# A change to a kernel

A Trainium2 kernel in Tile for eight cores. Each change is traced through the code before it is run; then its result is given, and at the end why.

## The inputs

From the reference program:

~~~python
D_MODEL = 1024
BATCH = 1
SEQ = 256
DEPTH = 2
N_A_LAYERS = DEPTH // 2
N_B_LAYERS = DEPTH - N_A_LAYERS
HEAD_DIM = 64
SB_HEADS = D_MODEL // HEAD_DIM
NSA_HEADS = D_MODEL // HEAD_DIM
NSA_KV_HEADS = 4
NSA_GROUP = NSA_HEADS // NSA_KV_HEADS
N_BRANCHES = 3
ROPE_DIMS = HEAD_DIM // 4
ROPE_THETA = 500000.0
D_FF = -(-8 * D_MODEL // (3 * 256)) * 256
Q_BLOCK = 128
SEL_Q_BLOCK = 64
CMP_BLOCK = 32
CMP_STRIDE = 16
CMP_HIDDEN = 4 * HEAD_DIM
SEL_BLOCK = 64
N_SEL = 8
N_LOCAL_SEL = 2
WINDOW = 512
EPS = 1e-6
NEG = -1e30
FORCE = 1e4
kernel_name = 'hybrid_stickbreak_nsa_yoco'
_drawn_inputs = setup_float32
def setup_float32(seed: int = 0) -> dict:
    key = jax.random.key(0)
    ks = jax.random.split(key, 22)
    f32 = jnp.float32
    def dense(k, shape):
        return jax.random.normal(k, shape, f32) * shape[-2] ** -0.5
    def gain(k, shape):
        return 1.0 + 0.02 * jax.random.normal(k, shape, f32)
    H, G, Dh = NSA_HEADS, NSA_KV_HEADS, HEAD_DIM
    return {
        'x': jax.random.normal(ks[0], (BATCH, SEQ, D_MODEL), f32),
        'ffn1_norm': gain(ks[1], (DEPTH, D_MODEL)),
        'ffn1_w_in': dense(ks[2], (DEPTH, D_MODEL, 2 * D_FF)),
        'ffn1_w_out': dense(ks[3], (DEPTH, D_FF, D_MODEL)),
        'mix_norm': gain(ks[4], (DEPTH, D_MODEL)),
        'ffn2_norm': gain(ks[5], (DEPTH, D_MODEL)),
        'ffn2_w_in': dense(ks[6], (DEPTH, D_MODEL, 2 * D_FF)),
        'ffn2_w_out': dense(ks[7], (DEPTH, D_FF, D_MODEL)),
        'sb_w_qkv': dense(ks[8], (N_A_LAYERS, D_MODEL, 3 * SB_HEADS * Dh)),
        'sb_w_out': dense(ks[9], (N_A_LAYERS, SB_HEADS * Dh, D_MODEL)),
        'kv_norm': gain(ks[10], (D_MODEL,)),
        'nsa_w_kv': dense(ks[11], (D_MODEL, 2 * N_BRANCHES * G * Dh)),
        'nsa_k_norm': gain(ks[12], (N_BRANCHES, Dh)),
        'cmp_pos_k': 0.1 * jax.random.normal(ks[13], (CMP_BLOCK, Dh), f32),
        'cmp_pos_v': 0.1 * jax.random.normal(ks[14], (CMP_BLOCK, Dh), f32),
        'cmp_k_w1': dense(ks[15], (CMP_BLOCK * Dh, CMP_HIDDEN)),
        'cmp_k_w2': dense(ks[16], (CMP_HIDDEN, Dh)),
        'cmp_v_w1': dense(ks[17], (CMP_BLOCK * Dh, CMP_HIDDEN)),
        'cmp_v_w2': dense(ks[18], (CMP_HIDDEN, Dh)),
        'nsa_w_in': dense(ks[19], (N_B_LAYERS, D_MODEL, H * Dh + N_BRANCHES * H)),
        'nsa_q_norm': gain(ks[20], (N_B_LAYERS, Dh)),
        'nsa_w_out': dense(ks[21], (N_B_LAYERS, H * Dh, D_MODEL)),
    }
def setup_float32(seed=0):
    import zlib
    import numpy as np
    out = dict(_drawn_inputs(seed))
    spreads = {}
    factors = {'ffn1_norm': 4.698,
     'mix_norm': 4.026,
     'ffn2_norm': 5.656,
     'kv_norm': 8.0,
     'nsa_k_norm': 8.0,
     'cmp_pos_k': 8.0,
     'cmp_pos_v': 23.049,
     'nsa_q_norm': 8.0}
    for name, (base, spread) in spreads.items():
        noise = np.random.default_rng([zlib.crc32(name.encode()), seed]).standard_normal(out[name].shape)
        drawn = base * np.exp(spread * noise) if base else spread * noise
        out[name] = __import__('jax').numpy.asarray(drawn.astype(out[name].dtype))
    for name, factor in factors.items():
        out[name] = (out[name] * factor).astype(out[name].dtype)
    return out
def setup_inputs():
    return {k: jnp.asarray(v).astype(jnp.bfloat16) for k, v in setup_float32(0).items()}
~~~

## The kernel

This version passes the check below. Parts that the changes do not touch are left out, as marked.

~~~python
import numpy as np
import concourse.bass as bass
from concourse import mybir
F32 = mybir.dt.float32
F16 = mybir.dt.float16
BF = mybir.dt.bfloat16
ALU = mybir.AluOpType
ACTF = mybir.ActivationFunctionType
AX = mybir.AxisListType
EPS = 1e-6
NEG = -1e30
T = 128
# ... lines 13 to 17 left out
def _tables():
    inv = (np.float32(500000.0) ** (-np.arange(0, 16, 2, dtype=np.float32) / np.float32(16))).astype(np.float32)
    p = np.arange(128)
    tab = np.zeros((128, 242), np.float32)
    for i, pos in enumerate((p, p + 128, p * 16 + 31)):
        ang = pos.astype(np.float32)[:, None] * inv[None, :]
        c, s = np.cos(ang), np.sin(ang)
        tab[:, 64 * i:64 * i + 64] = 1.0
        tab[:, 64 * i:64 * i + 16] = np.concatenate([c, c], axis=1)
        tab[:, 192 + 16 * i:208 + 16 * i] = np.concatenate([-s, s], axis=1)
    tab[:, 240] = (p >= 31) * 0.5
    tab[:, 241] = 0.5
    msk = np.zeros((128, 128 * 2 + 32), np.float32)
    t = p[:, None]
    s = p[None, :]
    msk[:, 0:128] = np.where(s >= t, NEG, 0.0)
    msk[:, 128:256] = np.where(s > t, NEG, 0.0)
    c = np.arange(16)[None, :]
    for k in range(2):
        ok = (16 * c + 31 <= t + 128 * k) & (c < 15)
        msk[:, 256 + 16 * k:272 + 16 * k] = np.where(ok, 0.0, NEG)
    return tab, msk
class _PT:
    def __init__(self, make, shape, dt):
        self.make, self.shape, self.dt, self.tile = make, shape, dt, None
        self.users = 0
        self.perm = False
    @property
    def t(self):
        if self.tile is None:
            self.tile = self.make(self.shape, self.dt)
        return self.tile
class _Plan:
    LAT = {"PE": 195, "DVE": 130, "ACT": 140, "POOL": 75, "LINK": 420, "EXT": 0}
    def __init__(self):
        self.ops, self.lastw, self.readers = [], {}, {}
        self.ch = 0
    def op(self, eng, dur, fn, r=(), w=(), lead=0):
        i = len(self.ops)
        bank = lambda k: k[0] if isinstance(k, tuple) and isinstance(k[0], _PT) else k
        r, w = list(dict.fromkeys(map(bank, r))), list(dict.fromkeys(map(bank, w)))
        preds, banks = set(), set()
        for k in r:
            if k in self.lastw:
                preds.add(self.lastw[k])
            rd = self.readers.setdefault(k, [])
            if isinstance(k, _PT):
                preds.update(x for x in rd if self.ops[x]["eng"] != eng)
            rd.append(i)
        for k in w:
            if k in self.lastw:
                preds.add(self.lastw[k])
            preds.update(x for x in self.readers.get(k, ()) if x != i)
            self.lastw[k] = i
            self.readers[k] = []
        for k in tuple(r) + tuple(w):
            if isinstance(k, _PT) and not k.perm:
                banks.add(k)
        for b in banks:
            b.users += 1
        self.ops.append(dict(eng=eng, dur=dur, fn=fn, preds=preds, banks=banks, lead=lead, ch=self.ch, w=[str(x)[-40:] for x in w]))
    def schedule(self, prio, nbanks, window):
# ... lines 80 to 90 left out
        while True:
# ... lines 92 to 117 left out
            for x in succ[i]:
                lat = (0 if eng == "PE" else 65) if ops[x]["eng"] == eng else self.LAT[eng]
# ... lines 120 to 127 left out
    def emit(self, nbanks, filler=None):
# ... lines 129 to 138 left out
        rng = np.random.default_rng(7)
        base = np.array(rank)
        first = np.array([o["ch"] == 0 for o in ops]) * 1.0
# ... lines 142 to 157 left out
        for est, i in order:
            if ops[i]["eng"] == "PE":
# ... lines 160 to 166 left out
def kernel(tc, ins, outs):
# ... lines 168 to 172 left out
    mb = np.concatenate([msk_np, np.eye(128, dtype=np.float32)], axis=1).astype(ml_dtypes.bfloat16)
    msk_d = nc.inline_tensor(mb, name="k_msk")
    id16_d = nc.inline_tensor(np.eye(128).astype(np.float16), name="k_id16")
    G = [list(range(8))]
    from contextlib import ExitStack
    with ExitStack() as es:
        W = es.enter_context(tc.sbuf_pool(name="w", bufs=1))
        R = es.enter_context(tc.sbuf_pool(name="recv", bufs=1))
        PS = es.enter_context(tc.psum_pool(name="ps", bufs=7))
# ... lines 182 to 184 left out
        def mkps(shape, dt):
            return PS.tile(shape, dt, name="ps", tag="ps")
        def ps(shape, dt=F32):
            return _PT(mkps, shape, dt)
        temps = {}
        def tmp(name, shape, dt):
            if name not in temps:
                temps[name] = W.tile(shape, dt, name=name)
            return temps[name]
        def D(n, k=1.04):
            return 70 + k * n
        def A(n, extra=0):
            return 55 + 0.84 * n + extra
        def M(passes, cols):
            return passes * max(30, cols * 0.515)
# ... lines 200 to 248 left out
        id16 = W.tile([128, 128], F16, name="id16")
        idbf = W.tile([128, 128], BF, name="idbf")
        gA_rows = W.tile([8, 128], BF, name="gA_rows")
        gO_rows = W.tile([8, 128], BF, name="gO_rows")
        msk = W.tile([128, 288], BF, name="msk")
# ... lines 254 to 257 left out
        load(act, idbf[:], msk_d[:, 288:416], "idbf", 0)
        load(act, gA_rows[:], ins["ffn1_norm"][0].rearrange("(k p) -> k p", p=128), "gA_rows", 0)
        load(act, id16[:], id16_d[:, :], "id16", 0)
# ... lines 261 to 267 left out
        def load_in(L, name, l):
            if L != "B1":
                wtile(L, "win")
            src = ins[name][l].rearrange("(k p) f -> p k f", p=128)
# ... lines 272 to 275 left out
        def load_out(L, name, l):
            if L != "B1":
                wtile(L, "wout")
            src = ins[name][l]
# ... lines 280 to 309 left out
        for dst, src in ((0, 2), (1, 4), (2, 3), (3, 5), (4, 0), (5, 1)):
# ... lines 311 to 314 left out
        gq = W.tile([128, 1, 64], BF, name="gq")
        small(gq[:], ins["nsa_q_norm"][:, :].partition_broadcast(128), "gq")
        w1, w2 = {}, {}
        posin = W.tile([32, 2, 2, 64], BF, name="posin")
        for i, s in enumerate("kv"):
            w1[s] = W.tile([128, 16, 256], BF, name="w1" + s)
            src = ins[f"cmp_{s}_w1"].rearrange("(j p) f -> p j f", p=128)
            for q in range(4):
                load(sp, w1[s][:, 4 * q:4 * q + 4, :], src[:, 4 * q:4 * q + 4, :], "w1" + s if q == 3 else None, 0.8)
            w2[s] = W.tile([128, 2, 64], BF, name="w2" + s)
# ... lines 325 to 354 left out
        def bcast(dst, src, tsrc, tdst, us, after=None, **kw):
            def go():
                s = next(semit)
                inc = cc.remote_dma_broadcast_einops(dst, src(), remote_sem=s, **kw)
# ... lines 359 to 373 left out
        op("DVE", 100, lambda: dve.tensor_copy(out=idf[:], in_=idbf[:]), r=["idbf"], w=["idf"])
        m2, rcol = {}, {}
        hA0 = [W.tile([128, 8, T], F16, name=f"hA0{c}") for c in range(2)]
        def a0_in(c):
            plan.ch = c
            pt = [ps([128, 4, T], BF), ps([128, 4, T], BF)]
            for q in range(2):
                def tr(q=q):
                    for k in range(4 * q, 4 * q + 4):
                        pe.transpose(pt[q].t[:, k % 4, :], xn_in[:, c, k * 128:(k + 1) * 128], idbf[:])
                op("PE", M(4, 105), tr, r=[f"x{c}", "idbf"], w=[(pt[q], 0)])
            op("DVE", D(512), lambda: dve.tensor_tensor(out=hA0[c][:, 0:4, :], in0=pt[0].t[:], in1=gA[:, 0:4].unsqueeze(2).to_broadcast([128, 4, T]), op=ALU.mult),
               r=[(pt[0], 0), "gA"], w=[("hA0", c, 0)])
            def second():
                for k in range(4):
                    act.activation(out=hA0[c][:, 4 + k, :], in_=pt[1].t[:, k, :], func=ACTF.Copy, scale=gA[:, 4 + k:5 + k])
            if c == 0:
                op("ACT", 4 * A(T, 93), second, r=[(pt[1], 0), "gA"], w=[("hA0", c, 1)])
            else:
                op("DVE", D(512), lambda: dve.tensor_tensor(out=hA0[c][:, 4:8, :], in0=pt[1].t[:], in1=gA[:, 4:8].unsqueeze(2).to_broadcast([128, 4, T]), op=ALU.mult),
                   r=[(pt[1], 0), "gA"], w=[("hA0", c, 1)])
# ... lines 395 to 397 left out
            op("ACT", A(1024, 90), lambda: act.activation(out=junk[:].rearrange("p k t -> p (k t)"), in_=xn_in[:, c, :], func=ACTF.Square, scale=1.0 / 16, accum_out=ms[:]), r=[f"x{c}"], w=[("ms", c)] + [("y", c, q) for q in range(2)])
            op("DVE", D(1), lambda: dve.tensor_scalar(out=m2["A0", c][:], in0=ms[:], scalar1=4 * EPS, scalar2=None, op0=ALU.add), r=[("ms", c)], w=[("m2", "A0", c)])
        def setup2():
            pg2 = ps([128, 8], BF)
            op("PE", 60, lambda: pe.transpose(pg2.t[:], gO_rows[:], idbf[0:8, 0:8]), r=["gO_rows", "idbf"], w=[(pg2, 0)])
            op("ACT", 80, lambda: act.copy(out=gO[:], in_=pg2.t[:]), r=[(pg2, 0)], w=["gO"])
        def stat(L, c):
            if L != "A0":
                m2[L, c] = tmp(f"m2{L}{c}", [128, 1], F32)
                op("DVE", D(8), lambda: dve.reduce_sum(out=m2[L, c][:], in_=ssx[L, c][:, :, 0], axis=AX.X), r=[("ssx", L, c)], w=[("m2", L, c)])
# ... lines 408 to 413 left out
        def ffn_in(L, c):
            plan.ch = c
            src = hA0[c] if L == "A0" else hgx[L, c]
# ... lines 417 to 419 left out
            pa, pb0, pb1 = ps([128, FF]), ps([128, 256]), ps([128, 96])
# ... lines 421 to 423 left out
            def mm(ks, p, o, n):
                for k in ks:
                    pe.matmul(p.t[:], lhsT=src[:, k, :], rhs=win[L][:, k, o:o + n], start=k == 0, stop=k == 7)
            parts = [(0, pa, 0, FF), (1, pb0, FF, 256), (1, pb1, FF + 256, 96)]
            if L == "A0":
                for j in range(2):
                    for q in range(4):
                        for jj, p, o, n in parts:
                            if jj == j:
                                op("PE", M(2, n), lambda q=q, p=p, o=o, n=n: mm((2 * q, 2 * q + 1), p, o, n), r=[("hA0", c, q // 2), ("win", L, j, q)], w=[(p, 0)])
            else:
                for j, p, o, n in parts:
                    op("PE", M(8, n), lambda p=p, o=o, n=n: mm(range(8), p, o, n), r=[("hgx", L, c), ("win", L, j)], w=[(p, 0)])
            op("ACT", A(FF, 93), lambda: act.activation(out=u[:], in_=pa.t[:], func=ACTF.Tanh, scale=rh[:]), r=[(pa, 0), ("rc", L, c)], w=[("th", c)])
            op("DVE", D(FF), lambda: dve.scalar_tensor_tensor(out=u[:], in0=u[:], scalar=1.0, in1=pa.t[:], op0=ALU.add, op1=ALU.mult), r=[("th", c), (pa, 0)], w=[("u", c)])
            pt = [ps([128, 2, T], F16), ps([128, T], F16)]
            for i, (p, o, n) in enumerate(((pb0, 0, 256), (pb1, 256, 96))):
                op("DVE", D(n), lambda p=p, o=o, n=n: dve.scalar_tensor_tensor(out=hd[:, o:o + n], in0=p.t[:], scalar=r2[:], in1=u[:, o:o + n], op0=ALU.mult, op1=ALU.mult),
                   r=[(p, 0), ("u", c), ("r2", c)], w=[("hd", c, i)])
            def tr0():
                for f in range(2):
                    pe.transpose(pt[0].t[:, f, :], hd[:, f * 128:(f + 1) * 128], id16[:])
            op("PE", M(2, T), tr0, r=[("hd", c, 0), "id16"], w=[(pt[0], 0)])
            op("PE", M(1, T), lambda: pe.transpose(pt[1].t[0:96, :], hd[:, 256:FF], id16[:]), r=[("hd", c, 1), "id16"], w=[(pt[1], 0)])
            op("ACT", A(256), lambda: act.copy(out=hdT[:, 0:2, :], in_=pt[0].t[:]), r=[(pt[0], 0)], w=[("hdT", c, 0)])
            op("DVE", D(T), lambda: dve.tensor_copy(out=hdT[0:96, 2, :], in_=pt[1].t[0:96, :]), r=[(pt[1], 0)], w=[("hdT", c, 1)])
            return hdT
        def y_copy(L, c, y, py):
            for q in range(2):
                src = lambda q=q: py[q].t[:]
                if q == 1:
                    op("ACT", A(512), lambda q=q, src=src: names.__setitem__(("y", L, c), act.copy(out=y[:, 4 * q:4 * q + 4, :], in_=src())), r=[(py[q], 0)], w=[("y", c, q)])
                else:
                    op("DVE", D(512), lambda q=q, src=src: dve.tensor_copy(out=y[:, 4 * q:4 * q + 4, :], in_=src()), r=[(py[q], 0)], w=[("y", c, q)])
# ... lines 458 to 463 left out
        def ffn_out(L, c, hd):
            plan.ch = c
            py = [ps([128, 4, T]), ps([128, 4, T])]
            hr = [("hdT", c, f) for f in range(2)] + [("wout", L)]
            if L == "B1":
                for n in range(2):
# ... lines 470 to 473 left out
                    op("PE", M(3, 512), mm, r=hr, w=[(py[n], i) for i in range(4)])
            else:
                for m in range(8):
# ... lines 477 to 480 left out
                    op("PE", M(3, T), mm, r=hr, w=[(py[m // 4], m % 4)])
            y_copy(L, c, tmp(f"y{c}", [128, 8, T], F16), py)
        def proj_out(L, c, w, wt, oT):
            plan.ch = c
            py = [ps([128, 4, T]), ps([128, 4, T])]
            for m in range(8):
                op("PE", M(1, T), lambda m=m: pe.matmul(py[m // 4].t[:, m % 4, :], lhsT=w[:, m * 128:(m + 1) * 128], rhs=oT[:], start=True, stop=True),
                   r=[("oT", c), wt], w=[(py[m // 4], m % 4)])
            y_copy(L, c, tmp(f"y{c}", [128, 8, T], F16), py)
        def upd(L, c):
            plan.ch = c
            N = NEXT[L]
            tg = ("trig", "a2a", L, c)
            pu = ps([128, T]) if N == "F" else hps[c]
            pv = (lambda: pu.t[:]) if N == "F" else (lambda: hv(c))
            if L == "A0":
                op("PE", M(1, T), lambda: pe.matmul(pv(), lhsT=xo_in[:, c, :], rhs=idbf[:], start=c == 0, stop=False, skip_group_check=True), r=["xo", "idbf", tg], w=[(pu, 0)])
            elif N == "F":
                op("PE", M(4, T), lambda: pe.matmul(pv(), lhsT=h[c][:], rhs=idf[:], start=True, stop=False), r=[("h", c), "idf", tg], w=[(pu, 0)])
            def sm():
                for k in range(8):
                    pe.matmul(pv(), lhsT=id16[:], rhs=a2a[L, c][:, k, :], start=False, stop=k == 7, skip_group_check=N != "F")
            op("PE", M(8, T), sm, r=[("a2a", L, c), "id16"], w=[(pu, 0)])
            if N == "F":
                pay = tmp(f"payF{c}", [128, T], BF)
                op("DVE", D(T), lambda: dve.tensor_copy(out=pay[:], in_=pv()), r=[(pu, 0)], w=[("payF", c)])
# ... lines 507 to 510 left out
            op("DVE", D(T), lambda: names.__setitem__(("pay", N, c), dve.tensor_scalar(out=pay[:], in0=pv(), scalar1=gO[:, g:g + 1], scalar2=None, op0=ALU.mult)),
# ... lines 512 to 514 left out
            op("ACT", A(T), lambda: act.activation(out=sq[:], in_=pv(), func=ACTF.Square), r=[(pu, 0)], w=[("sq", c)])
            pss = ps([128, 2])
            if N == "B1":
                op("DVE", D(T), lambda: dve.tensor_copy(out=h[c][:], in_=pv()), r=[(pu, 0)], w=[("h", c)])
            op("PE", 40, lambda: pe.matmul(pss.t[:], lhsT=sq[:], rhs=ones_bf[:, 0:2], start=True, stop=True), r=[("sq", c)], w=[(pss, 0)])
            ss = tmp(f"ss{c}", [128, 1], F32)
            k4 = 4.0 if N in ("B0", "A1", "B1") else 1.0
            op("ACT", A(1), lambda: names.__setitem__(("ss", N, c), act.activation(out=ss[:], in_=pss.t[:, 0:1], func=ACTF.Copy, scale=k4, bias=k4 * EPS / 8)), r=[(pss, 0)], w=[("ss", c)])
            bcast(ssx[N, c][:], lambda: ss[:], ("ss", c), ("ssx", N, c), 20, repeat="R p c -> S p R c")
            if N == "A1":
                pk = tmp(f"pk{c}", [128, T], F16)
                op("ACT", A(T, 93), lambda: act.activation(out=pk[:], in_=pv(), func=ACTF.Copy, scale=gO[:, GI["K"]:GI["K"] + 1]), r=[(pu, 0), "gO"], w=[("pk", c)])
# ... lines 527 to 532 left out
        def sb(c):
            plan.ch = c
            S = (c + 1) * T
            src = hgx["S", c]
            st = [("hgx", "S", c)]
            rc = rstd("S", c)
            pkv, pqq, pkT = ps([128, 256]), ps([128, T]), ps([128, T], F16)
            def mkv():
                for k in range(8):
                    pe.matmul(pkv.t[:], lhsT=src[:, k, :], rhs=wqkv[:, k, 128:384], start=k == 0, stop=k == 7)
            op("PE", M(8, 256), mkv, r=st + [("wqkv", 1), ("wqkv", 2)], w=[(pkv, 0)])
            def mq():
                for k in range(8):
                    pe.matmul(pqq.t[:], lhsT=wqkv[:, k, 0:128], rhs=src[:, k, :], start=k == 0, stop=k == 7)
            op("PE", M(8, T), mq, r=st + [("wqkv", 0)], w=[(pqq, 0)])
            kn = tmp(f"kn{c}", [128, 128], F16)
            op("DVE", D(T), lambda: dve.tensor_scalar(out=kn[:], in0=pkv.t[:, 0:128], scalar1=rc[:], scalar2=None, op0=ALU.mult), r=[(pkv, 0), ("rc", "S", c)], w=[("kn", c)])
            op("PE", M(1, T), lambda: pe.transpose(pkT.t[:], kn[:], id16[:]), r=[("kn", c), "id16"], w=[(pkT, 0)])
            qT = tmp(f"qT{c}", [128, T], F16)
            op("ACT", A(T), lambda: act.mul(out=qT[:], in_=pqq.t[:], mul=0.125), r=[(pqq, 0)], w=[("qT", c)])
            rh = tmp(f"rh{c}", [128, 1], F32)
            op("DVE", D(1), lambda: dve.tensor_scalar(out=rh[:], in0=rc[:], scalar1=0.5, scalar2=None, op0=ALU.mult), r=[("rc", "S", c)], w=[("rh", c)])
            for hh in range(2):
                sl = slice(hh * 64, hh * 64 + 64)
                op("DVE", D(T), lambda hh=hh, sl=sl: dve.tensor_copy(out=skz[sl, hh, c * T:(c + 1) * T], in_=pkT.t[sl, :]),
                   r=[(pkT, 0)], w=[("skz", c, hh)])
            for hh in range(2):
                op("ACT", A(64, 93), lambda hh=hh: act.activation(out=svz[c][:, hh, hh * 64:hh * 64 + 64], in_=pkv.t[:, 128 + hh * 64:192 + hh * 64], func=ACTF.Copy, scale=rc[:]),
# ... lines 561 to 569 left out
            po = ps([128, T])
            for hh in range(2):
                pz = ps([128, S])
                pw = ps([128, c + 1, T], F16)
                def zz(hh=hh, pz=pz):
                    pe.matmul(pz.t[:], lhsT=qT[:], rhs=skz[:, hh, 0:S], start=True, stop=False)
                    pe.matmul(pz.t[:, c * T:S], lhsT=idbf[:], rhs=msk[:, 0:128], start=False, stop=True)
                op("PE", M(1, S + T), zz, r=[("qT", c), "idbf", "msk"] + [("skz", x, hh) for x in range(c + 1)], w=[(pz, 0)])
                op("ACT", A(S, 93), lambda hh=hh, pz=pz: act.activation(out=e[:, hh, :], in_=pz.t[:], func=ACTF.Tanh, scale=rh[:]), r=[(pz, 0), ("rh", c)], w=[("e", c, hh)])
                op("DVE", D(S, .55), lambda hh=hh: dve.tensor_scalar(out=p[:, hh, :], in0=e[:, hh, :], scalar1=-0.5, scalar2=0.5, op0=ALU.mult, op1=ALU.add), r=[("e", c, hh)], w=[("p", c, hh)])
                op("DVE", D(S, 2.1), lambda hh=hh: dve.tensor_tensor_scan(out=sx[:, hh, 0:S][:, ::-1], data0=p[:, hh, :][:, ::-1], data1=p[:, hh, :][:, ::-1], initial=1.0, op0=ALU.mult, op1=ALU.bypass),
                   r=[("p", c, hh)], w=[("sx", c, hh)])
                op("DVE", D(S), lambda hh=hh: dve.tensor_tensor(out=w[:, hh, :], in0=sx[:, hh, 1:S + 1], in1=sx[:, hh, 0:S], op=ALU.subtract), r=[("sx", c, hh)], w=[("w", c, hh)])
                def tr(hh=hh, pw=pw):
                    for b in range(c + 1):
                        pe.transpose(pw.t[:, b, :], w[:, hh, b * T:(b + 1) * T], id16[:])
                op("PE", M(c + 1, T), tr, r=[("w", c, hh), "id16"], w=[(pw, 0)])
                op("ACT", A(S), lambda hh=hh, pw=pw: act.copy(out=wT[:, hh], in_=pw.t[:]), r=[(pw, 0)], w=[("wT", c, hh)])
                def oo(hh=hh):
                    for b in range(c + 1):
                        pe.matmul(po.t[:], lhsT=svz[b][:, hh, :], rhs=wT[:, hh, b, :], start=hh == 0 and b == 0, stop=hh == 1 and b == c)
                op("PE", M(c + 1, T), oo, r=[("wT", c, hh)] + [("svz", x, hh) for x in range(c + 1)], w=[(po, 0)])
            op("ACT", A(T), lambda: act.copy(out=oT[:], in_=po.t[:]), r=[(po, 0)], w=[("oT", c)])
            proj_out("S", c, wsbo, "wsbo", oT)
        rA, rB = {}, {}
        def setup_rope():
            def one(key, P, B, gain, ti, tok):
                rA[key] = W.tile([128, B, 64], F32, name=f"rA{key}")
                rB[key] = W.tile([128, B, 16], F32, name=f"rB{key}")
                cx = tab[0:P, 64 * ti:64 * ti + 64].unsqueeze(1).to_broadcast([P, B, 64])
                op("DVE", D(64 * B), lambda: dve.tensor_tensor(out=rA[key][0:P], in0=gain, in1=cx, op=ALU.mult), r=["tab", tok], w=[("rA", key)])
                for i in range(2):
# ... lines 602 to 644 stand in the diff
        def setup_pos():
            for i, s in enumerate("kv"):
                pp = ps([128, 32], BF)
                op("PE", 40, lambda i=i, pp=pp: pe.transpose(pp.t[:], posin[:, i, :, :].rearrange("p a b -> p (a b)"), idbf[0:32, 0:32]), r=["pos" + s, "idbf"], w=[(pp, 0)])
                x2_write(s, lambda pp=pp: pp.t[:], (pp, 0), 0, 32, "pos")
        def setup_wqg():
            op("DVE", D(48), lambda: dve.tensor_copy(out=wq[:, :, 128:134].rearrange("p k (b h) -> p k b h", b=3),
                                                     in_=wg[:].rearrange("p k (b h) -> p k b h", b=3)[:, :, :, bass.ds(pidv * 2, 2)]), r=["wg"], w=["wqg"])
        def kv(c):
            plan.ch = c
            src = hgx["K", c]
            pk = ps([128, 384])
            def mm():
                for k in range(8):
                    pe.matmul(pk.t[:], lhsT=src[:, k, :], rhs=wkv[:, k, :], start=k == 0, stop=k == 7)
            op("PE", M(8, 384), mm, r=[("hgx", "K", c), "wkv"], w=[(pk, 0)])
            rc = rcol["A1", c]
            rt = ("rc", "A1", c)
            kc = tmp(f"kc{c}", [128, 256], F32)
            op("ACT", A(128), lambda: act.copy(out=kc[:, 0:128], in_=pk.t[:, 0:128]), r=[(pk, 0)], w=[("kc", c, 0)])
            op("ACT", A(128), lambda: act.copy(out=kc[:, 128:256], in_=pk.t[:, 256:384]), r=[(pk, 0)], w=[("kc", c, 1)])
            un, ssq = rope_pre(f"k{c}", ("k", c), 128, 2, lambda: kc[:, 0:128].rearrange("p (b d) -> p b d", b=2), ("kc", c, 0), f"k{c}")
            ak = tmp(f"ak{c}", [128, 2], F32)
            op("DVE", D(2), lambda: dve.scalar_tensor_tensor(out=ssq[:, 1:3], in0=m2["A1", c][:].to_broadcast([128, 2]), scalar=EPS / 4, in1=ssq[:, 1:3], op0=ALU.mult, op1=ALU.add),
               r=[("ssq", ("k", c), 0), ("ssq", ("k", c), 1), ("m2", "A1", c)], w=[("sse", "k", c)])
            op("POOL", 680, lambda: pool_e.tensor_tensor(out=ak[:], in0=ssq[:, 1:3], in1=nhalf[:, 0:2], op=ALU.pow), r=[("sse", "k", c)], w=[("ak", c)])
            op("ACT", A(128, 93), lambda: act.activation(out=nvz[c][:, :, 64:128], in_=pk.t[:, 128:256].rearrange("p (b d) -> p b d", b=2), func=ACTF.Copy, scale=rc[:]), r=[(pk, 0), rt], w=[("nvz", c)])
# ... lines 672 to 689 stand in the diff
            b0 = 0 if c == 0 else 7
            nb = 7 if c == 0 else 8
            nn = b0 + nb
            for s in "kv":
                ph = ps([128, 2, 7, n])
                xt = [("X2", s, i, k) for i in range(2) for k in (("pos", 0) if c == 0 else (0, 1))]
                for m in range(2):
                    def mm(s=s, m=m, ph=ph):
                        for j in range(16):
                            rhs = X2[s][:, st + 2 * j:st + 2 * j + 16 * (n - 1) + 1:16].unsqueeze(1).to_broadcast([128, 7, n])
                            pe.matmul(ph.t[:, m], lhsT=w1[s][:, j, m * 128:(m + 1) * 128], rhs=rhs, start=j == 0, stop=j == 15)
                    op("PE", M(16, 9), mm, r=xt + ["w1" + s], w=[(ph, m)])
                pht = [(ph, 0), (ph, 1)]
                if c == 0:
                    op("DVE", D(2), lambda s=s, ph=ph: dve.tensor_copy(out=cbias[s][:], in_=ph.t[:, :, 0, 0]), r=pht, w=[("cb", s)])
                xh = tmp("xh" + s, [128, 2, 8], F32)
                th = tmp("cth" + s, [128, 2, 8], F32)
                for m in range(2):
                    op("DVE", D(8), lambda s=s, m=m, ph=ph, xh=xh: dve.tensor_scalar(out=xh[:, m, 0:nb], in0=ph.t[:, m, 0, o:o + nb], scalar1=cbias[s][:, m:m + 1], scalar2=0.5, op0=ALU.add, op1=ALU.mult),
                       r=[(ph, m), ("cb", s)], w=[("xh", s, m)])
                op("ACT", A(16), lambda xh=xh, th=th: act.activation(out=th[:, :, 0:nb], in_=xh[:, :, 0:nb], func=ACTF.Tanh), r=[("xh", s, 0), ("xh", s, 1)], w=[("cth", s)])
                op("DVE", D(16), lambda s=s, xh=xh, th=th: dve.scalar_tensor_tensor(out=hcmp[s][:, :, b0:b0 + nb], in0=th[:, :, 0:nb], scalar=1.0, in1=xh[:, :, 0:nb], op0=ALU.add, op1=ALU.mult),
                   r=[("cth", s), ("xh", s, 0), ("xh", s, 1)], w=[("hcmp", s)])
            pcs = [ps([128, 64]), ps([128, 64])]
# ... lines 714 to 720 stand in the diff
            op("ACT", A(64), lambda: act.copy(out=kcc[0:nn, :], in_=pcs[0].t[0:nn, :]), r=[(pcs[0], 0)], w=["kcc"])
            un, ssq = rope_pre("c", "c", nn, 1, lambda: kcc[0:nn, :].unsqueeze(1), "kcc", "c")
# ... lines 723 to 733 stand in the diff
            src = hgx["N", c]
            pq = ps([128, 134])
            def mm():
                for k in range(8):
# ... lines 738 to 804 stand in the diff
                    def tr(hh=hh, b=b, pw=pw):
# ... lines 806 to 812 stand in the diff
                    op("DVE", D(hf * T), lambda hh=hh, pw=pw: dve.tensor_copy(out=wT[:, hh * hf:(hh + 1) * hf, :], in_=pw.t[:]), r=[(pw, 0), (pw, 1)], w=[("nwT", c, hh)])
                else:
                    op("ACT", A(hf * T), lambda hh=hh, pw=pw: act.copy(out=wT[:, hh * hf:(hh + 1) * hf, :], in_=pw.t[:]), r=[(pw, 0), (pw, 1)], w=[("nwT", c, hh)])
                op("ACT", A(T), lambda hh=hh, pwc=pwc: act.copy(out=wTc[:, hh], in_=pwc.t[:]), r=[(pwc, 0)], w=[("nwTc", c, hh)])
                def oo(hh=hh):
                    o = 64 * (1 - hh)
                    n = 0
                    for b in range(2):
                        for k in range(c + 1):
                            pe.matmul(po.t[:], lhsT=nvz[k][:, b, o:o + 128], rhs=wT[:, hh * hf + b * (c + 1) + k, :], start=hh == 0 and n == 0, stop=False)
                            n += 1
                    pe.matmul(po.t[:], lhsT=vcz[c][:, o:o + 128], rhs=wTc[:, hh, :], start=False, stop=hh == 1)
                op("PE", M(hf + 1, T), oo, r=[("nwT", c, hh), ("nwTc", c, hh), ("vcz", c)] + [("nvz", x) for x in range(c + 1)], w=[(po, 0)])
            op("ACT", A(T), lambda: act.copy(out=oT[:], in_=po.t[:]), r=[(po, 0)], w=[("oT", c)])
# ... lines 827 to 834 left out
        for a_ in deferred:
            small(*a_)
# ... lines 837 to 864 left out
        kv(0)
# ... lines 866 to 869 left out
        kv(1)
# ... lines 871 to 886 left out
        warm = PS.tile([128, 256], F32, name="warm", tag="ps")
# ... lines 888 to 890 left out
~~~

## The check

Each version is built for the chip and then run in the instruction-level simulator with its race detector on. The run must end, and the outputs must be finite and agree with the reference within bounds. A version can fail by a data race, a semaphore race, a deadlock, NaN or inf, wrong values, a read of memory that it has not written, or a refusal by the build. The simulator fills memory that was never written with NaN and refuses most reads of bytes that still belong to an earlier tile. Tile gives a tile its slot at its first write; tiles of one tag take their slots in the order in which the code first writes them, while other ready work may be reordered; a deadlock over slots is found when the kernel is built.

## Change 1, to the kernel above

~~~diff
--- before.py
+++ after.py
@@ -602,43 +602,48 @@
                     sx_ = tab[0:P, 192 + 16 * ti + 8 * i:200 + 16 * ti + 8 * i].unsqueeze(1).to_broadcast([P, B, 8])
                     op("DVE", D(8 * B), lambda i=i, sx_=sx_: dve.tensor_tensor(out=rB[key][0:P, :, 8 * i:8 * i + 8], in0=gain[:, :, 8 - 8 * i:16 - 8 * i], in1=sx_, op=ALU.mult),
                        r=["tab", tok], w=[("rB", key, i)])
+            op("DVE", D(64), lambda: dve.tensor_scalar(out=gq[:], in0=gq[:], scalar1=1.0 / 64, scalar2=None, op0=ALU.mult), r=["gq"], w=["gqs"])
             for c in range(2):
                 one(f"k{c}", 128, 2, gk[:, 1:3, :], c, "gk")
-                one(f"q{c}", 128, 1, gq[:, 0:1, :], c, "gq")
+                one(f"q{c}", 128, 1, gq[:, 0:1, :], c, "gqs")
             one("c", 16, 1, gk[0:16, 0:1, :], 2, "gk")
-        def rope_pre(key, tk, P, B, src, stok, pc_name):
+        def rope_pre(key, tk, P, B, src, stok, pc_name, sqs=0.125, dt=F32):
             ssq = tmp(f"ssq{pc_name}", [128, 3], F32)
             jk = tmp(f"jk{pc_name}", [128, 64], F16)
-            un = tmp(f"un{pc_name}", [128, 2, 64], F32)
+            un = tmp(f"un{pc_name}", [128, 2, 64], dt)
             tt = tmp(f"tt{pc_name}", [128, 2, 16], F32)
             a_, b_ = rA[key], rB[key]
             bb = b_.shape[1]
             def bc(ap, n, B_):
                 return ap if bb == B_ else ap.to_broadcast([P, B_, n])
+            op("DVE", D(64 * B), lambda: dve.tensor_tensor(out=un[0:P, 0:B, :], in0=src(), in1=bc(a_[0:P], 64, B), op=ALU.mult), r=[stok, ("rA", key)], w=[("un", tk)])
+            half = lambda ap: ap.rearrange("p b (i d) -> p b i d", i=2)
+            op("DVE", D(16 * B), lambda: dve.tensor_tensor(out=half(tt[0:P, 0:B, :]), in0=half(src()[:, :, 0:16])[:, :, ::-1, :], in1=half(bc(b_[0:P], 16, B)), op=ALU.mult),
+               r=[stok, ("rB", key, 0), ("rB", key, 1)], w=[("tt", tk, 0)])
+            op("DVE", D(16 * B), lambda: dve.tensor_tensor(out=un[0:P, 0:B, 0:16], in0=un[0:P, 0:B, 0:16], in1=tt[0:P, 0:B, :], op=ALU.add), r=[("tt", tk, 0), ("un", tk)], w=[("un", tk)])
             for b in range(B):
-                op("ACT", A(64, 93), lambda b=b: act.activation(out=jk[0:P, :], in_=src()[:, b, :], func=ACTF.Square, scale=0.125, accum_out=ssq[0:P, 1 + b:2 + b]), r=[stok], w=[("ssq", tk, b)])
-            op("DVE", D(64 * B), lambda: dve.tensor_tensor(out=un[0:P, 0:B, :], in0=src(), in1=bc(a_[0:P], 64, B), op=ALU.mult), r=[stok, ("rA", key)], w=[("un", tk)])
-            for i in range(2):
-                op("DVE", D(8 * B), lambda i=i: dve.tensor_tensor(out=tt[0:P, 0:B, 8 * i:8 * i + 8], in0=src()[:, :, 8 - 8 * i:16 - 8 * i], in1=bc(b_[0:P, :, 8 * i:8 * i + 8], 8, B), op=ALU.mult),
-                   r=[stok, ("rB", key, i)], w=[("tt", tk, i)])
-            op("DVE", D(16 * B), lambda: dve.tensor_tensor(out=un[0:P, 0:B, 0:16], in0=un[0:P, 0:B, 0:16], in1=tt[0:P, 0:B, :], op=ALU.add), r=[("tt", tk, 0), ("tt", tk, 1), ("un", tk)], w=[("un", tk)])
+                op("ACT", A(64, 130), lambda b=b: act.activation(out=jk[0:P, :], in_=src()[:, b, :], func=ACTF.Square, scale=sqs, accum_out=ssq[0:P, 1 + b:2 + b]), r=[stok], w=[("ssq", tk, b)])
             return un, ssq
-        nkz = W.tile([128, 2, 256], F16, name="nkz")
+        nkz = W.tile([128, 2, 2, 256], F16, name="nkz")
         dve.memset(nkz[:], 0.0)
         nvz = [W.tile([128, 2, 192], F16, name=f"nvz{c}") for c in range(2)]
         for c in range(2):
             dve.memset(nvz[c][:], 0.0)
         X2 = {s: W.tile([128, 32 + 256], F16, name="X2" + s) for s in "kv"}
-        hcmp = {s: W.tile([128, 2, 16], F16, name="hcmp" + s) for s in "kv"}
+        hcmp = {s: W.tile([128, 2, 128], F16, name="hcmp" + s) for s in "kv"}
         for s in "kv":
             dve.memset(X2[s][:], 0.0)
             dve.memset(hcmp[s][:], 0.0)
         cbias = {s: W.tile([128, 2], F32, name="cbias" + s) for s in "kv"}
-        kcz = [W.tile([128, 16], F16, name=f"kcz{c}") for c in range(2)]
-        vcz = [W.tile([16, 192], F16, name=f"vcz{c}") for c in range(2)]
+        kcz = [W.tile([128, 2, 16], F16, name=f"kcz{c}") for c in range(2)]
+        vcz = [W.tile([128, 192], F16, name=f"vcz{c}") for c in range(2)]
+        kcr = W.tile([128, 128], F16, name="kcr")
+        dve.memset(kcr[:], 0.0)
+        prcs = [W.tile([128, 2, 128], F16, name=f"nprc{c}") for c in range(2)]
         for c in range(2):
             dve.memset(kcz[c][:], 0.0)
             dve.memset(vcz[c][:], 0.0)
+            dve.memset(prcs[c][:], 0.0)
         def x2_write(s, src, stok, col, n, tok):
             op("ACT", A(n), lambda: act.copy(out=X2[s][0:64, col:col + n], in_=src()[0:64, :]), r=[stok], w=[("X2", s, 0, tok)])
             op("ACT", A(n), lambda: act.copy(out=X2[s][64:128, col - 1 if col else 0:col + n - 1], in_=src()[64:128, (0 if col else 1):]), r=[stok], w=[("X2", s, 1, tok)])
@@ -672,18 +677,20 @@
             cd = tmp(f"cd{c}", [128, 2, 2, 64], F16)
             op("DVE", D(256), lambda: dve.tensor_scalar(out=cd[:], in0=kc[:, 128:256].rearrange("p (b d) -> p b d", b=2).unsqueeze(2).to_broadcast([128, 2, 2, 64]),
                                                         scalar1=rc[:], scalar2=2.0, op0=ALU.mult, op1=ALU.mult), r=[("kc", c, 1), rt], w=[("cd", c)])
-            kr = tmp(f"kr{c}", [128, 2, 64], F16)
+            kr = tmp(f"kr{c}", [128, 2, 2, 64], F16)
             for b in range(2):
-                op("DVE", D(64), lambda b=b: dve.tensor_scalar(out=kr[:, b, :], in0=un[:, b, :], scalar1=ak[:, b:b + 1], scalar2=None, op0=ALU.mult), r=[("un", ("k", c)), ("ak", c)], w=[("kr", c, b)])
-            pt = ps([128, T], F16)
+                op("DVE", D(128), lambda b=b: dve.tensor_scalar(out=kr[:, b], in0=un[:, b:b + 1, :].to_broadcast([128, 2, 64]), scalar1=ak[:, b:b + 1], scalar2=None, op0=ALU.mult), r=[("un", ("k", c)), ("ak", c)], w=[("kr", c, b)])
+            pt = ps([128, 2, T], F16)
             ptc = ps([128, 2, T], F16)
             for i in range(2):
                 op("PE", M(1, T), lambda i=i: pe.transpose(ptc.t[:, i, :], cd[:, i].rearrange("p a d -> p (a d)"), id16[:]), r=[("cd", c), "id16"], w=[(ptc, i)])
-            op("PE", M(1, T), lambda: pe.transpose(pt.t[:], kr[:].rearrange("p b d -> p (b d)"), id16[:]), r=[("kr", c, 0), ("kr", c, 1), "id16"], w=[(pt, 0)])
+            for b in range(2):
+                op("PE", M(1, T), lambda b=b: pe.transpose(pt.t[:, b, :], kr[:, b].rearrange("p a d -> p (a d)"), id16[:]), r=[("kr", c, b), "id16"], w=[(pt, b)])
             for i, s in enumerate("kv"):
                 x2_write(s, lambda i=i: ptc.t[:, i, :], (ptc, i), 32 + c * T, T, c)
-            op("DVE", D(T), lambda: dve.tensor_copy(out=nkz[0:64, 0, c * T:(c + 1) * T], in_=pt.t[0:64, :]), r=[(pt, 0)], w=[("nkz", c, 0)])
-            op("DVE", D(T), lambda: dve.tensor_copy(out=nkz[64:128, 1, c * T:(c + 1) * T], in_=pt.t[64:128, :]), r=[(pt, 0)], w=[("nkz", c, 1)])
+            for hh in range(2):
+                sl = slice(64 * hh, 64 * hh + 64)
+                op("DVE", D(256), lambda hh=hh, sl=sl: dve.tensor_copy(out=nkz[sl, hh, :, c * T:(c + 1) * T], in_=pt.t[sl, :, :]), r=[(pt, 0), (pt, 1)], w=[("nkz", c, hh)])
         def cmp(c):
             plan.ch = c
             st, n, o = (0, 9, 2) if c == 0 else (9 * 16, 8, 0)
@@ -714,7 +721,7 @@
             for i, s in enumerate("kv"):
                 def mm2(i=i, s=s):
                     for m in range(2):
-                        pe.matmul(pcs[i].t[0:nn, :], lhsT=hcmp[s][:, m, 0:nn], rhs=w2[s][:, m, :], start=m == 0, stop=m == 1)
+                        pe.matmul(pcs[i].t[:], lhsT=hcmp[s][:, m, :], rhs=w2[s][:, m, :], start=m == 0, stop=m == 1)
                 op("PE", M(2, 64), mm2, r=[("hcmp", s), "w2" + s], w=[(pcs[i], 0)])
             op("ACT", A(64), lambda: act.copy(out=vcz[c][0:nn, 64:128], in_=pcs[1].t[0:nn, :]), r=[(pcs[1], 0)], w=[("vcz", c)])
             kcc = tmp("kcc", [16, 64], F32)
@@ -723,11 +730,12 @@
             ak = tmp("akc", [128, 1], F32)
             op("DVE", D(1), lambda: dve.tensor_scalar(out=ssq[0:nn, 1:2], in0=ssq[0:nn, 1:2], scalar1=EPS, scalar2=None, op0=ALU.add), r=[("ssq", "c", 0)], w=["ssec"])
             op("POOL", 520, lambda: pool_e.tensor_tensor(out=ak[0:nn], in0=ssq[0:nn, 1:2], in1=nhalf[0:nn, 0:1], op=ALU.pow), r=["ssec"], w=["akc"])
-            kr = tmp("kcr", [16, 64], F16)
-            op("DVE", D(64), lambda: dve.tensor_scalar(out=kr[0:nn, :], in0=un[0:nn, 0, :], scalar1=ak[0:nn, :], scalar2=None, op0=ALU.mult), r=[("un", "c"), "akc"], w=["kcr"])
-            pt = ps([64, 16], F16)
-            op("PE", 40, lambda: pe.transpose(pt.t[:, 0:nn], kr[0:nn, :], id16[0:nn, 0:nn]), r=["kcr", "id16"], w=[(pt, 0)])
-            op("ACT", A(16), lambda: act.copy(out=kcz[c][0:64, 0:nn], in_=pt.t[:, 0:nn]), r=[(pt, 0)], w=[("kcz", c)])
+            kr = kcr
+            op("DVE", D(128), lambda: dve.tensor_scalar(out=kr[0:nn, :].rearrange("p (a d) -> p a d", a=2), in0=un[0:nn, 0:1, :].to_broadcast([nn, 2, 64]), scalar1=ak[0:nn, :], scalar2=None, op0=ALU.mult), r=[("un", "c"), "akc"], w=["kcr"])
+            pt = ps([128, T], F16)
+            op("PE", M(1, T), lambda: pe.transpose(pt.t[:], kr[:], id16[:]), r=["kcr", "id16"], w=[(pt, 0)])
+            for hh in range(2):
+                op("ACT", A(16), lambda sl=slice(64 * hh, 64 * hh + 64), hh=hh: act.copy(out=kcz[c][sl, hh, 0:nn], in_=pt.t[sl, 0:nn]), r=[(pt, 0)], w=[("kcz", c, hh)])
         def nsa(c):
             plan.ch = c
             S = (c + 1) * T
@@ -738,67 +746,58 @@
                     pe.matmul(pq.t[:], lhsT=src[:, k, :], rhs=wq[:, k, :], start=k == 0, stop=k == 7)
             op("PE", M(8, 134), mm, r=[("hgx", "N", c), "wq", "wqg"], w=[(pq, 0)])
             stat("N", c)
-            qf = tmp(f"qf{c}", [128, 134], F32)
-            op("ACT", A(134), lambda: act.copy(out=qf[:], in_=pq.t[:]), r=[(pq, 0)], w=[("qf", c)])
-            un, ssq = rope_pre(f"q{c}", ("q", c), 128, 2, lambda: qf[:, 0:128].rearrange("p (b d) -> p b d", b=2), ("qf", c), f"q{c}")
+            un, ssq = rope_pre(f"q{c}", ("q", c), 128, 2, lambda: pq.t[:, 0:128].rearrange("p (b d) -> p b d", b=2), (pq, 0), f"q{c}", 1.0 / 64, F16)
+            qf = tmp(f"qf{c}", [128, 6], F32)
+            op("ACT", A(6), lambda: act.copy(out=qf[:], in_=pq.t[:, 128:134]), r=[(pq, 0)], w=[("qf", c)])
             ak = tmp(f"aq{c}", [128, 3], F32)
             m_ = m2["N", c]
-            op("DVE", D(2), lambda: dve.scalar_tensor_tensor(out=ssq[:, 1:3], in0=m_[:].to_broadcast([128, 2]), scalar=EPS, in1=ssq[:, 1:3], op0=ALU.mult, op1=ALU.add),
+            op("DVE", D(2), lambda: dve.scalar_tensor_tensor(out=ssq[:, 1:3], in0=m_[:].to_broadcast([128, 2]), scalar=EPS / 64, in1=ssq[:, 1:3], op0=ALU.mult, op1=ALU.add),
                r=[("ssq", ("q", c), 0), ("ssq", ("q", c), 1), ("m2", "N", c)], w=[("sse", "q", c)])
             op("POOL", 680, lambda: pool_e.tensor_tensor(out=ak[:, 1:3], in0=ssq[:, 1:3], in1=nhalf[:, 0:2], op=ALU.pow), r=[("sse", "q", c)], w=[("aq", c)])
             op("POOL", 520, lambda: pool_e.tensor_tensor(out=ak[:, 0:1], in0=m_[:], in1=nhalf[:, 0:1], op=ALU.pow), r=[("m2", "N", c)], w=[("rcN", c)])
             g = tmp(f"gt{c}", [128, 3, 2], F32)
             gl = tmp(f"gl{c}", [128, 6], F32)
-            op("DVE", D(6), lambda: dve.tensor_scalar(out=gl[:], in0=qf[:, 128:134], scalar1=ak[:, 0:1], scalar2=0.5, op0=ALU.mult, op1=ALU.mult), r=[("qf", c), ("rcN", c)], w=[("gl", c)])
+            op("DVE", D(6), lambda: dve.tensor_scalar(out=gl[:], in0=qf[:], scalar1=ak[:, 0:1], scalar2=0.5, op0=ALU.mult, op1=ALU.mult), r=[("qf", c), ("rcN", c)], w=[("gl", c)])
             op("ACT", A(6), lambda: act.activation(out=g[:].rearrange("p b h -> p (b h)"), in_=gl[:], func=ACTF.Tanh), r=[("gl", c)], w=[("g", c)])
             op("DVE", D(2), lambda: dve.tensor_scalar(out=g[:, 0, :], in0=g[:, 0, :], scalar1=1.0, scalar2=tab[:, 240 + c:241 + c], op0=ALU.add, op1=ALU.mult), r=[("g", c), "tab"], w=[("g0", c)])
             op("DVE", D(4), lambda: dve.tensor_scalar(out=g[:, 1:3, :], in0=g[:, 1:3, :], scalar1=1.0, scalar2=None, op0=ALU.add), r=[("g", c)], w=[("g1", c)])
-            qr = tmp(f"qr{c}", [128, 2, 2, 64], F16)
-            qd = tmp(f"qd{c}", [128, 2, T], F16)
-            pt = [ps([128, T], F16), ps([128, T], F16)]
+            qd = tmp(f"qd{c}", [128, T], F16)
+            pt = ps([128, T], F16)
             mx = tmp(f"mx{c}", [128, 2, 3], F32)
             sm = tmp(f"sm{c}", [128, 2, 3], F32)
             pr = tmp(f"att{c}", [128, 4 * S], F16)[:].rearrange("p (h b s) -> p h b s", h=2, b=2)
-            prc = tmp(f"nprc{c}", [128, 2, 16], F16)
+            prc = prcs[c]
             wT = tmp(f"nwT{c}", [128, 4 * (c + 1), T], F16)
-            wTc = tmp(f"nwTc{c}", [16, 2, T], F16)
+            wTc = tmp(f"nwTc{c}", [128, 2, T], F16)
             oT = tmp(f"oT{c}", [128, T], F16)
             po = ps([128, T])
-            for hh in range(2):
-                if hh == 0:
-                    op("DVE", D(128), lambda hh=hh: dve.tensor_scalar(out=qr[:, hh], in0=un[:, hh:hh + 1, :].to_broadcast([128, 2, 64]), scalar1=ak[:, 1 + hh:2 + hh], scalar2=None, op0=ALU.mult), r=[("un", ("q", c)), ("aq", c)], w=[("qr", c, hh)])
-                else:
-                    op("ACT", A(128, 93), lambda hh=hh: act.activation(out=qr[:, hh], in_=un[:, hh:hh + 1, :].to_broadcast([128, 2, 64]), func=ACTF.Copy, scale=ak[:, 1 + hh:2 + hh]), r=[("un", ("q", c)), ("aq", c)], w=[("qr", c, hh)])
-                op("PE", M(1, T), lambda hh=hh: pe.transpose(pt[hh].t[:], qr[:, hh].rearrange("p a d -> p (a d)"), id16[:]), r=[("qr", c, hh), "id16"], w=[(pt[hh], 0)])
-                if hh == 0:
-                    op("DVE", D(T), lambda hh=hh: dve.tensor_copy(out=qd[:, hh], in_=pt[hh].t[:]), r=[(pt[hh], 0)], w=[("qd", c, hh)])
-                else:
-                    op("ACT", A(T), lambda hh=hh: act.copy(out=qd[:, hh], in_=pt[hh].t[:]), r=[(pt[hh], 0)], w=[("qd", c, hh)])
+            op("PE", M(1, T), lambda: pe.transpose(pt.t[:], un[:].rearrange("p b d -> p (b d)"), id16[:]), r=[("un", ("q", c)), "id16"], w=[(pt, 0)])
+            op("DVE", D(T), lambda: dve.tensor_copy(out=qd[:], in_=pt.t[:]), r=[(pt, 0)], w=[("qd", c)])
             pc = ps([128, 2, 16])
             def zc():
                 for hh in range(2):
-                    pe.matmul(pc.t[:, hh, :], lhsT=qd[:, hh, :], rhs=kcz[c][:], start=True, stop=False)
+                    pe.matmul(pc.t[:, hh, :], lhsT=qd[:], rhs=kcz[c][:, hh, :], start=True, stop=False)
                     pe.matmul(pc.t[:, hh, :], lhsT=idbf[:], rhs=msk[:, 256 + 16 * c:272 + 16 * c], start=False, stop=True)
-            op("PE", 140, zc, r=[("qd", c, 0), ("qd", c, 1), "msk", "idbf", ("kcz", c)], w=[(pc, 0)])
+            op("PE", 140, zc, r=[("qd", c), "msk", "idbf", ("kcz", c, 0), ("kcz", c, 1)], w=[(pc, 0)])
             for hh in range(2):
                 z = ps([128, 2, S])
                 def zz(hh=hh, z=z):
-                    pe.matmul(z.t[:], lhsT=qd[:, hh, :], rhs=nkz[:, :, 0:S], start=True, stop=False)
+                    pe.matmul(z.t[:], lhsT=qd[:], rhs=nkz[:, hh, :, 0:S], start=True, stop=False)
                     pe.matmul(z.t[:, :, c * T:S], lhsT=idbf[:], rhs=msk[:, 128:256].unsqueeze(1).to_broadcast([128, 2, 128]), start=False, stop=True)
-                op("PE", M(1, 2 * S + 256), zz, r=[("qd", c, hh), "msk", "idbf"] + [("nkz", x, b) for x in range(c + 1) for b in range(2)], w=[(z, 0)])
+                op("PE", M(1, 2 * S + 256), zz, r=[("qd", c), "msk", "idbf"] + [("nkz", x, hh) for x in range(c + 1)], w=[(z, 0)])
                 op("DVE", D(2 * S), lambda hh=hh, z=z: dve.tensor_reduce(out=mx[:, hh, 1:3], in_=z.t[:], axis=AX.X, op=ALU.max), r=[(z, 0)], w=[("mx", c, hh, 1)])
                 op("DVE", D(16), lambda hh=hh: dve.tensor_reduce(out=mx[:, hh, 0:1], in_=pc.t[:, hh, :], axis=AX.X, op=ALU.max), r=[(pc, hh)], w=[("mx", c, hh, 0)])
-                op("DVE", D(3), lambda hh=hh: dve.tensor_scalar(out=mx[:, hh, :], in0=mx[:, hh, :], scalar1=-0.125, scalar2=None, op0=ALU.mult), r=[("mx", c, hh, 0), ("mx", c, hh, 1)], w=[("nm", c, hh)])
+                op("DVE", D(3), lambda hh=hh: dve.tensor_scalar(out=mx[:, hh, :], in0=mx[:, hh, :], scalar1=ak[:, 1 + hh:2 + hh], scalar2=-1.0, op0=ALU.mult, op1=ALU.mult), r=[("mx", c, hh, 0), ("mx", c, hh, 1), ("aq", c)], w=[("nm", c, hh)])
                 for b in range(2):
-                    op("ACT", A(S, 93), lambda hh=hh, b=b, z=z: act.activation(out=pr[:, hh, b, :], in_=z.t[:, b, :], func=ACTF.Exp, scale=0.125, bias=mx[:, hh, 1 + b:2 + b], accum_out=sm[:, hh, 1 + b:2 + b]),
+                    op("ACT", A(S, 186), lambda hh=hh, b=b, z=z: act.activation(out=pr[:, hh, b, :], in_=z.t[:, b, :], func=ACTF.Exp, scale=ak[:, 1 + hh:2 + hh], bias=mx[:, hh, 1 + b:2 + b], accum_out=sm[:, hh, 1 + b:2 + b]),
                        r=[(z, 0), ("nm", c, hh)], w=[("pr", c, hh, b)])
-                op("ACT", A(16, 93), lambda hh=hh: act.activation(out=prc[:, hh, :], in_=pc.t[:, hh, :], func=ACTF.Exp, scale=0.125, bias=mx[:, hh, 0:1], accum_out=sm[:, hh, 0:1]),
+                op("ACT", A(16, 186), lambda hh=hh: act.activation(out=prc[:, hh, 0:16], in_=pc.t[:, hh, :], func=ACTF.Exp, scale=ak[:, 1 + hh:2 + hh], bias=mx[:, hh, 0:1], accum_out=sm[:, hh, 0:1]),
                    r=[(pc, hh), ("nm", c, hh)], w=[("prc", c, hh)])
                 prt = [("prc", c, hh), ("pr", c, hh, 0), ("pr", c, hh, 1)]
                 op("DVE", D(6), lambda hh=hh: dve.reciprocal(out=sm[:, hh, :], in_=sm[:, hh, :]), r=prt, w=[("sm", c, hh)])
                 op("DVE", D(6), lambda hh=hh: dve.tensor_tensor(out=sm[:, hh, :], in0=sm[:, hh, :], in1=g[:, :, hh], op=ALU.mult), r=[("sm", c, hh), ("g0", c), ("g1", c)], w=[("smg", c, hh)])
                 pw = ps([128, 2 * (c + 1), T], F16)
-                pwc = ps([16, T], F16)
+                pwc = ps([128, T], F16)
                 for b in range(2):
                     op("DVE", D(S, .5), lambda hh=hh, b=b: dve.tensor_scalar(out=pr[:, hh, b, :], in0=pr[:, hh, b, :], scalar1=sm[:, hh, 1 + b:2 + b], scalar2=None, op0=ALU.mult),
                        r=[("smg", c, hh)], w=[("pr", c, hh, b)])
@@ -806,7 +805,7 @@
                         for k in range(c + 1):
                             pe.transpose(pw.t[:, b * (c + 1) + k, :], pr[:, hh, b, k * T:(k + 1) * T], id16[:])
                     op("PE", M(c + 1, T), tr, r=[("pr", c, hh, b), "id16"], w=[(pw, b)])
-                op("DVE", D(16), lambda hh=hh: dve.tensor_scalar(out=prc[:, hh, :], in0=prc[:, hh, :], scalar1=sm[:, hh, 0:1], scalar2=None, op0=ALU.mult), r=[("smg", c, hh)], w=[("prc", c, hh)])
+                op("DVE", D(16), lambda hh=hh: dve.tensor_scalar(out=prc[:, hh, 0:16], in0=prc[:, hh, 0:16], scalar1=sm[:, hh, 0:1], scalar2=None, op0=ALU.mult), r=[("smg", c, hh)], w=[("prc", c, hh)])
                 op("PE", M(1, T), lambda hh=hh, pwc=pwc: pe.transpose(pwc.t[:], prc[:, hh, :], id16[:]), r=[("prc", c, hh), "id16"], w=[(pwc, 0)])
                 hf = 2 * (c + 1)
                 if hh == 0:
~~~

### Trace

Step 1. Inventory in diff order.
- `setup_rope`: a new in-place scale of `gq` by 1/64, token "gqs"; the q tables read "gqs".
- `rope_pre`: new arguments `sqs` and `dt`; `un` takes `dt`; the two `tt` multiplies become one with a reversed middle dimension; the squares move to the end.
- Tiles: `nkz` [128,2,2,256]; `hcmp` [128,2,128]; `kcz` [128,2,16]; `vcz` [128,192]; new `kcr` and `prcs`, all memset to zero.
- `kv`: `kr` [128,2,2,64], `pt` [128,2,T], two transposes, two copies into `nkz`.
- `cmp`: a 128-wide second matmul, a 128x128 transpose, two copies into `kcz`.
- `nsa`: `rope_pre` reads `pq` in PSUM with scale 1/64 and F16; `qf` shrinks to six columns; `qr` goes; one `pt` and one `qd`; scores carry the raw query and `Exp` takes `scale=ak`.
- `nsa` tail: `prc`, `pwc` and `wTc` are 128 wide.

Step 2. Is the `gq` scale ordered and exact? The op reads "gq" and writes "gqs"; `one(f"q{c}", ..., "gqs")` follows in plan order, so `rA` and `rB` see the scaled gain. 1/64 is a power of two, so bf16 loses nothing.

Step 3. Does the merged `tt` match the old pair? Old: tt[0:8] = src[8:16]*b[0:8] and tt[8:16] = src[0:8]*b[8:16]. New: `half(src()[:, :, 0:16])[:, :, ::-1, :]` puts i=0 on src[8:16] and i=1 on src[0:8], while `half(bc(b_...))` keeps order. The values agree. For q, bb=1 and B=2, so `b` is a zero-step broadcast; for k, bb=2 and the AP passes as is; for c, B=1. Each operand has partition plus at most (b,i,d), three free dimensions. The Trainium skill's page on DVE operands names the tensor-tensor layout as three 3-D patterns; its SBUF page takes partitions separately through dim 0, so three free dimensions are read as fitting.

Step 4. Is PSUM input legal? `un` and `tt` have one PSUM input, `pq`, and SBUF tables; the limit is one PSUM tensor input for VectorE. The ACT squares and the `qf` copy also read `pq`. Different engines reading one bank: `preds.update(x for x in rd if self.ops[x]["eng"] != eng)` orders them in the plan, and Tile serializes same-bank pairs. Every reader lists `(pq, 0)`, so `users` counts it and the bank is not freed early.

Step 5. Slots. `nsa` has one transpose bank fewer; `pq` lives a little longer but its readers need only tables and itself. `pt` in `kv` is 512 bytes and still one bank. `pwc` [128,T] F16 is 256 bytes. No new cycle appears; the left-out scheduler body cannot be checked.

Step 6. Key layout. `kr[:, b]` holds k twice along `a`; its transpose `pt[:, b]` has k on rows 0-63 and again on 64-127. `nkz[sl, hh, :, c*T:(c+1)*T]` takes rows of half hh, partitions matching, and the other half stays zero from the memset. `qd` is the transpose of `un` as (b d), so rows 0-63 are head 0 and 64-127 head 1. `zz` with `nkz[:, hh, :, 0:S]` therefore picks head hh against both branches. At c=1, `z` is 2*256*4 = 2048 bytes, one bank. The tokens `("nkz", x, hh)` are the ones `kv` writes.

Step 7. Compressed path. c=0: nn=7; c=1: nn=15. `pcs[i].t[:]` is [128,64] from `hcmp[s][:, m, :]`, whose unused columns are memset zero. `kcr[0:nn]` is written, rows nn to 127 stay zero, and the full transpose reads no unwritten byte. At c=1 rows 0-14 are rewritten, covering c=0's. `kcz[c][sl, hh, 0:nn]` goes block by half; column 15 remains zero. `zc` reads both `("kcz", c, 0)` and `("kcz", c, 1)`, which are written.

Step 8. Tail. `prc[:, hh, 0:16]` is written by `Exp`; columns 16-127 are zero. `pwc` is fully written by the 128x128 transpose, so `wTc` has all 128 rows. `vcz[c][:, o:o + 128]` has zero rows beyond nn. The extra 112 contraction rows add 0*0.

Step 9. Scale algebra. Square scale 1/64 gives sum q²/4096 = mean(q²)/64. `EPS / 64` times m2 matches. So ak = 8/rms. `un` = q*gain/64, and un*ak = gain*q/(8*rms): the old 0.125 is included once. The bias is -max*ak. The gain is about 8, so `un` is roughly q/8, which gives F16 ample room if q is of ordinary size.

Step 10. Can masked rows break under the new scale? For c=0 and p below 31 every compressed column carries NEG. z is absorbed in fp32, so all 16 entries equal one value N near -1e30, and max = N. The bias is `mx*ak*-1`, rounded to fp32 by DVE. `Exp` then forms ak*N + bias. Formerly the scale was 0.125, a power of two, so the product was exact and the argument was 0. Now ak is arbitrary. If the product is rounded first, it equals the DVE product and the argument is exactly 0: exp = 1, sum 16, and the gate `tab[:, 240]` zeroes the row. If the multiply-add rounds once, the leftover is up to half an ulp of 1e30*ak, around 1e22: exp gives inf or 0. An inf makes 1/inf = 0 and then inf*0 = NaN; a 0 makes 1/0 = inf, times gate 0 = NaN.

Step 11. Which of the two applies? The Trainium skill's ScalarE page states a single-rounding multiply-add on silicon. The check, however, runs in a simulator, and no printed line shows whether it evaluates scale and bias fused or as two fp32 operations. This stays open as the one real hazard; a software model in plain fp32 arithmetic would round the product and cancel exactly. Rows with at least one valid column have a finite max of moderate size, and masked entries go to exp of a huge negative, which is 0; those are safe either way. The `z` branches always have the diagonal valid.

Step 12. Remaining places. `ak[:, 1 + hh:2 + hh]` is written by POOL under `("aq", c)`, which the `nm` op reads, and `Exp` follows `nm`. `gl` uses `qf[:]` of six columns. No old name `qr` or `qd[:, hh]` remains. SBUF growth is about 3 KiB against small savings, and the total cannot be formed.

Step 13. Weighing. Layout, zero padding, tokens and algebra all close. The only candidate failure is NaN from fully masked compressed rows, conditional on fused rounding in the simulator. The riskiest new access is the full-width transpose of `kcr` and `prc`, closed by `dve.memset(kcr[:], 0.0)` and `dve.memset(prcs[c][:], 0.0)`. The forecast is a pass, with NaN as the alternative.

Verdict before the run: it passes the check (chance of passing: 66 in 100).

### Result

The version produced NaN or inf.

~~~text
concourse.bass_interp.WorkerFailure: Worker process crashed during simulation: 1 (exit code 1), 2 (exit code 1), 4 (exit code 1), 5 (exit code 1), 6 (exit code 1), 7 (exit code 1), 8 (exit code 1)
Worker 1 raised bass_rust.NonfiniteError: dt.float32@ps_1504_set:[[32, 128], [1, 16]]_acted has 256 nonfinite elements, 12.5%
(The other workers' errors are in this exception's `raised`, and on stderr.)
~~~

## Trying a fix

Step 10 found it: Worker 1's activation reads the float32 tile `ps_1504_set` as `[[32, 128], [1, 16]]`, matching `pc.t[:, hh, :]`. Its 256 nonfinite elements equal 16 masked rows by 16 columns. A compressed mask small enough for `ak` rounding keeps each masked row's sum positive.

~~~diff
--- before.py
+++ after.py
@@ -36,5 +36,5 @@
     for k in range(2):
         ok = (16 * c + 31 <= t + 128 * k) & (c < 15)
-        msk[:, 256 + 16 * k:272 + 16 * k] = np.where(ok, 0.0, NEG)
+        msk[:, 256 + 16 * k:272 + 16 * k] = np.where(ok, 0.0, -1048576.0)
     return tab, msk
 class _PT:
~~~

The mask becomes 2^20, exact in bf16. For `ak` near one, the fused leftover is a few hundredths, so `Exp` stays near 1 at the row maximum and the zero gate meets a finite reciprocal. Partly masked rows still give 0 unless `ak` falls near 0.001, which would need a query rms in the thousands. Counts and space stay equal. The remaining risk is a second fault hidden by the NaN, such as F16 accuracy. Chance of passing: 88 in 100.

The patched version passed the check.

The run confirms that the compressed mask's magnitude was the fault and that no second failure was hidden; the patched version was not run on a chip. The patch is a cure for values in range: the residue now scales with `ak` times 2^20, and masked sums stay positive and finite. It gives up a mask that dwarfs any score, so suppression depends on `ak` not being tiny. The other masks keep `NEG`: `msk[:, 128:256]` always leaves the diagonal valid, and `msk[:, 0:128]`, which masks the diagonal too, feeds a `Tanh` that has no bias to cancel.

## Why change 1 failed

The deciding rule is the Trainium skill's ScalarE page: scale and bias enter one multiply-add with a single rounding. The old 0.125 and -0.125, powers of two, kept the products exact and the cancellation complete. A chip would likely be harmed by the failing version too, though it was not run there: the page reports the fused rounding as measured on trn2.

The trace in hindsight. Step 10 worked out the failing arithmetic in full; step 11 then threw it away. It cited the single-rounding multiply-add and still preferred "a software model in plain fp32 arithmetic would round the product and cancel exactly", which nothing printed supports. The only stated rule for that engine pointed to the residue, so the finding should have carried the forecast in step 13.

Step 10's other branch, a negative residue giving sum 0 and 1/0, has the same cause and is removed in the patched version too. Step 12 called the SBUF savings small; the printed shapes give growth of about 3.4 KiB and savings of 3 KiB per partition, so the net is almost nothing. Step 13 named the `kcr` and `prc` transposes as riskiest; the compressed `Exp` was.

To carry over. When a softmax scale stops being a power of two, check rows whose every entry carries the huge mask: a bias rounded on one engine need not cancel the product inside ScalarE's fused multiply-add.
